# A change to a kernel

A Trainium2 kernel in raw Bass. Each change is traced through the code before it is run; then its result is given, and at the end why.

## The inputs

From the reference program:

~~~python
D_MODEL = 1024
BATCH = 1
SEQ = 256
DEPTH = 1
D_MIX = D_MODEL
HG_WIDTH = D_MIX // 2
HG_DK = 128
HG_DV = 128
HG_HEADS = HG_WIDTH // HG_DV
HG_CHUNK = 64
NSA_WIDTH = D_MIX - HG_WIDTH
NSA_DH = 64
NSA_HEADS = NSA_WIDTH // NSA_DH
NSA_KV_HEADS = 2
NSA_GROUP = NSA_HEADS // NSA_KV_HEADS
CMP_LEN = 32
CMP_STRIDE = 16
SLC_LEN = 64
SLC_TOPK = 16
WIN = 512
Q_BLOCK = 128
PLE_DIM = 256
PEER_HEADS = 8
PEER_NKEYS = 128
PEER_N = PEER_NKEYS * PEER_NKEYS
PEER_DKEY = 256
PEER_TOPK = 16
PEER_TOKEN_BLOCK = 128
EPS = 1e-6
KV_WIDTH = NSA_KV_HEADS * NSA_DH
SPLIT_SIZES = (HG_WIDTH, HG_WIDTH, HG_WIDTH, HG_WIDTH, NSA_WIDTH,
               KV_WIDTH, KV_WIDTH, KV_WIDTH, KV_WIDTH, KV_WIDTH, KV_WIDTH, 3 * NSA_HEADS)
SPLIT_POINTS = tuple(int(v) for v in np.cumsum(SPLIT_SIZES)[:-1])
D_IN = int(sum(SPLIT_SIZES))
DEPTH_2 = 2
GRID_W = 64
CTX_LEN = 256
N_MIXERS = 4
HEAD_DIM = 64
ROPE_THETA = 10000.0
NA_HEADS = 16
NA_WIN_H = 8
NA_WIN_W = 16
GQA_HEADS = 16
SWA_HEADS = 16
def setup_inputs(seed=0):
    out = dict(first_inputs(seed))
    for name, value in second_inputs(seed + 1).items():
        if name != "x":
            out[name + "_2"] = value
    return out
def setup_inputs(seed=0):
    import zlib
    import numpy as np
    out = dict(_drawn_inputs(seed))
    spreads = {}
    factors = {'hg_lb_logits': 5.987,
     'hg_out_norm': 4.235,
     'nsa_q_norm': 3.884,
     'nsa_k_norm': 4.191,
     'cmp_pe': 2.918,
     'nsa_out_norm': 3.095,
     'ffn_norm': 2.823,
     'ple_gate_norm': 8.0,
     'ada_b_2': 3.045,
     'norm_mix_2': 8.0,
     'norm_ffn_2': 8.0,
     'norm_final_2': 2.718,
     'na_rpb_2': 8.0,
     'gqa_q_gain_2': 8.0,
     'gqa_k_gain_2': 8.0}
    for name, (base, spread) in spreads.items():
        noise = np.random.default_rng([zlib.crc32(name.encode()), seed]).standard_normal(out[name].shape)
        drawn = base * np.exp(spread * noise) if base else spread * noise
        out[name] = __import__('jax').numpy.asarray(drawn.astype(out[name].dtype))
    for name, factor in factors.items():
        out[name] = (out[name] * factor).astype(out[name].dtype)
    return out
~~~

## The kernel

This version passes the check below. Parts that the changes do not touch are left out, as marked.

~~~python
from contextlib import ExitStack
import numpy as np
import concourse.bass as bass
from concourse import mybir
F32 = mybir.dt.float32
F32R = mybir.dt.float32r
I32 = mybir.dt.int32
U32 = mybir.dt.uint32
ACT = mybir.ActivationFunctionType
ALU = mybir.AluOpType
AX = mybir.AxisListType
P = 128
D = 1024
C = D // P
T = 256
TB = T // P
TC = 256
# ... lines 18 to 24 left out
CMP_LEN, CMP_STRIDE = 32, 16
N_CMP = (T - CMP_LEN) // CMP_STRIDE + 1
# ... lines 27 to 31 left out
HEADS, DH = 16, 64
# ... lines 33 to 36 left out
N_MOD = 6
LAYERS = 2
# ... lines 39 to 46 stand in the diff
NSA_ORDER = [h for c in range(NSA_G) for h in (c, NSA_G + c)]
GQA_ORDER = [h for k in (0, 2) for c in range(4) for h in (4 * k + c, 4 * k + 4 + c)]
# ... lines 49 to 85 left out
    half = DH // 2
    inv = (1.0 / (np.float32(ROPE_THETA) ** (np.arange(0, half, 2, dtype=np.float32) / np.float32(half)))).astype(np.float32)
# ... lines 88 to 90 left out
    t["cos"] = np.tile(np.cos(ang), (2, 1))
    t["sin"] = np.tile(np.sin(ang), (2, 1))
# ... lines 93 to 97 left out
    def __init__(self, handle):
        self.h, self.base = handle, 0
    def at(self, n):
        return self.base + n
    def advance(self, n):
        self.base += n
def build(nc, dr):
    ctx = ExitStack()
    with ctx:
        def sem(name):
            return ctx.enter_context(nc.semaphore(name))
        def signal(name):
            return Signal(sem(name))
# ... lines 111 to 119 left out
        eps = ctx.enter_context(nc.sbuf_tensor("eps", [P, 1], F32))
        mod = ctx.enter_context(nc.sbuf_tensor("mod", [P, LAYERS, N_MOD * C, 2], F32))
        gs1 = ctx.enter_context(nc.sbuf_tensor("gs1", [P, LAYERS, C, 2], F32))
        gs2 = ctx.enter_context(nc.sbuf_tensor("gs2", [P, LAYERS, C, 2], F32))
        tokens = ctx.enter_context(ExitStack())
        hT = tokens.enter_context(nc.sbuf_tensor("hT", [P, C, T], F32, side="right"))
        ps = ctx.enter_context(nc.psum_tensor("ps", [P, 8, 512], F32))
        def v(name, i=0, n=1):
            return vec[:, VEC_AT[name] + i:VEC_AT[name] + i + n]
        def k(name, a=0, b=None):
            w = dict(CONSTS)[name]
            return kon[:, CONST_AT[name] + a:CONST_AT[name] + (w if b is None else b)]
# ... lines 132 to 136 left out
        dve_evacuated = signal("dve_evacuated")
        squares_done = signal("squares_done")
        sums_done = signal("sums_done")
        root_done = signal("root_done")
        rstd_done = signal("rstd_done")
        scaled_done = signal("scaled_done")
        rounded_done = signal("rounded_done")
# ... lines 144 to 149 stand in the diff
        count = {True: 0, False: 0}
# ... lines 151 to 161 left out
        def add_lot():
            lot = len(at_ada)
# ... lines 164 to 169 stand in the diff
        add_lot()
        add_lot()
        at_wout = add_pieces("w_out_t")
# ... lines 173 to 178 left out
        at_plew = add_pieces("ple_gate_t")
        at_qkv = [None] * LAYERS
        at_o = [None] * LAYERS
# ... lines 182 to 220 left out
        class Parted:
            def __init__(self, src, parts, chunks):
                self.src, self.parts, self.chunks = src, parts, chunks
            def buffers(self, own):
                pass
            def act(self, act, before):
                for c in range(self.chunks):
                    before(c)
                    act.activation(self.parts[0][:, c, :], self.src[:, c, :], ACT.Copy).then_inc(rounded_done.h, 1)
            def pe(self, pe):
                pass
            def dve(self, dve, before):
                for c in range(self.chunks):
                    before(c)
                    dve.wait_ge(rounded_done.h, rounded_done.at(c + 1))
                    dve.tensor_tensor(self.parts[1][:, c, :], self.src[:, c, :], self.parts[0][:, c, :].bitcast(F32),
                                      ALU.subtract).then_inc(parted_done.h, 1)
            def end(self):
# ... lines 239 to 263 stand in the diff
                    act.activation(self.rstd[:, :], self.root[:, :], ACT.Exp, scale=-0.5).then_inc(rstd_done.h, 1)
                if self.parts:
                    for c in range(C):
                        before(c)
                        act.wait_ge(scaled_done.h, scaled_done.at(c + 1))
                        for s in range(self.segs):
                            t = self.segment(s)
                            kind, add = (ACT.Copy, {}) if self.shift is None else (ACT.Identity, {"bias": self.shift(c, s)})
# ... lines 272 to 287 stand in the diff
                        dve.wait_ge(squares_done.h, squares_done.at(c))
                        dve.wait_ge(dve_squares.h, dve_squares.at(c))
# ... lines 290 to 294 left out
                for c in range(C + 1):
# ... lines 296 to 301 left out
                    if self.parts and c >= 1:
                        before(c - 1)
                        dve.wait_ge(rounded_done.h, rounded_done.at(c))
                        for s in range(self.segs):
# ... lines 306 to 309 left out
                            else:
                                ins = dve.scalar_tensor_tensor(out=low, in0=x[:, c - 1, t], scalar=self.shift(c - 1, s), in1=high,
# ... lines 312 to 320 stand in the diff
        def products(pe, place, stationary, moving, start, stop):
            (wh, wl), (xh, xl) = stationary, moving
# ... lines 323 to 329 stand in the diff
                for j in jobs:
# ... lines 331 to 343 left out
            with ExitStack() as own, nc.Block() as block:
# ... lines 345 to 347 left out
                def _(sp):
                    if sync:
                        sync(sp)
                    loads(sp, at + RAW)
                @block.tensor
                def _(pe):
# ... lines 354 to 357 left out
                    for t, (n_pc, per, width, jobs) in enumerate(tiles):
# ... lines 359 to 367 left out
                        for g in range(g0, g0 + n_pc):
# ... lines 369 to 371 left out
                            for i in range(per):
# ... lines 373 to 376 left out
                                for j, (kind, a, b, _, _) in enumerate(jobs):
                                    if kind == "wide":
                                        w, y = [v_[:, i, a:a + P] for v_ in wp], [v_[:, c, b] for v_ in x]
                                    else:
# ... lines 381 to 386 stand in the diff
                        g0, _ = spans[t]
                        act.wait_ge(piece_used, pieces[g0 + tiles[t][0] - 1][3] + 1)
# ... lines 389 to 394 stand in the diff
                        before.act(act, lambda c: [split_hi(act, g) for g in of_first(c)])
# ... lines 396 to 405 left out
                def _(dve):
# ... lines 407 to 416 left out
                    for t, (n_pc, _, _, _) in enumerate(tiles):
                        for i in range(n_pc):
                            if spans[t][0] + i >= split_upto[0] and not (before and t == 0):
                                split_lo(dve, spans[t][0] + i)
                            if t >= 1 and i == min(1, n_pc - 1):
# ... lines 422 to 433 stand in the diff
            return [(4, 2, 512, [("wide", j * P, slice(x0, x0 + w), *out(4 * t + j)) for j in range(4)]) for t in range(n // 4)]
        def copied(n, dst, scale=None):
            if n % 2 == 0:
                return (lambda act, place: act.activation(dst, place, ACT.Copy, scale=1.0 if scale is None else scale)), None
            if scale is None:
                return None, lambda dve, place: dve.tensor_copy(dst, place)
            return None, lambda dve, place: dve.tensor_scalar(dst, place, scale, None, ALU.mult)
        def head_norm_stage(x, n, gain, lot=None, logs=False):
# ... lines 442 to 448 left out
                def _(sp):
                    if lot is not None:
                        loads(sp, lot_end(lot) + RAW)
# ... lines 452 to 463 left out
                def _(pe):
                    pe.wait_ge(squares_done.h, squares_done.at(1))
                    for g in range(groups):
                        mm = pe.matmul(ps[:, g, :], k("ones64"), sq[:, g * 512:g * 512 + 512], start=True, stop=True)
                    mm.then_inc(sums_done.h, 1)
                    if lot is not None:
                        ada_lot_pe(pe, lot, 4)
                @block.vector
                def _(dve):
                    if not logs:
                        dve.wait_ge(root_done.h, root_done.at(1))
                        dve.reciprocal(flat_rstd, sq[:, :]).then_inc(rstd_done.h, 1)
                    dve.wait_ge(rstd_done.h, rstd_done.at(1))
                    for c in range(n):
                        dve.scalar_tensor_tensor(out=x[:, c, :], in0=x[:, c, :], scalar=gain(c), in1=rstd[:, c, :],
                                                 op0=ALU.mult, op1=ALU.mult)
# ... lines 480 to 488 left out
        def lot_end(lot):
            a, b = lot_tiles(lot)
            return at_ada[lot] + 4 * (b - a)
# ... lines 492 to 524 left out
        def ada_lot_pe(pe, lot, bank0):
            for t in range(*lot_tiles(lot)):
                ada_tile_pe(pe, t, lot, bank0)
        def ada_lot_act(act, lot, bank0):
            for t in range(*lot_tiles(lot)):
                ada_tile_act(act, t, lot, bank0)
# ... lines 531 to 535 left out
        aH = [mixer.enter_context(nc.sbuf_tensor(n, [P, C, T], F32R)) for n in ("aT_hi", "aT_lo")]
# ... lines 537 to 541 left out
        mixT = mb("mixT", [P, C, T])
# ... lines 543 to 549 left out
            def _(sp):
                sp.dma_start(hT[:, :, :], dr["x_t"]).then_inc(start_loaded, 16)
                sp.dma_start(vec[:, :], dr["vecs"]).then_inc(start_loaded, 16)
                sp.dma_start(kon[:, :], dr["consts"]).then_inc(start_loaded, 16)
                loads(sp, RAW)
                sp.dma_start(mkon[:, :], dr["mix_consts"]).then_inc(mix_loaded, 16)
                sp.dma_start(cmp_pe[:, :, :], dr["cmp_pe_t"]).then_inc(mix_loaded, 16)
                sp.dma_start(cmp_w2[:, :, :], dr["cmp_w2_t"]).then_inc(mix_loaded, 16)
            @block.vector
            def _(dve):
                dve.memset(eps[:, :], EPS)
                dve.wait_ge(start_loaded, 48)
# ... lines 562 to 569 left out
        with ExitStack() as own, nc.Block() as block:
            def ob(name, shape):
                return own.enter_context(nc.sbuf_tensor(name, shape, F32))
# ... lines 573 to 588 left out
            def _(act):
# ... lines 590 to 608 left out
                for b in range(TB):
                    act.wait_ge(hg_pe, 8 + b)
                    act.activation(osq[:, b, :], ps[:, b, :], ACT.Square).then_inc(hg_act, 1)
# ... lines 612 to 617 stand in the diff
                dve.tensor_scalar(v("gqa_q"), v("gqa_q"), DH ** -0.5, None, ALU.mult)
# ... lines 619 to 662 left out
                for b in range(TB):
                    for h in range(4):
                        o = slice(h * P, h * P + P)
                        dve.scalar_tensor_tensor(out=on[:, h, b * P:b * P + P], in0=ps[:, b, o], scalar=v("hg_out", h), in1=rstd[:, b, o],
                                                 op0=ALU.mult, op1=ALU.mult).then_inc(hg_dve, 1)
                dve.wait_ge(hg_dve, 37)
# ... lines 669 to 675 stand in the diff
                ada_lot_pe(pe, HG_LOT, 4)
# ... lines 677 to 696 left out
                for b in range(TB):
# ... lines 698 to 707 left out
                    mm.then_inc(hg_pe, 1)
                pe.wait_ge(hg_act, 13)
# ... lines 710 to 716 stand in the diff
        gates = mb("gates", [P, TB, 3 * NSA_HEADS])
        cmp_act, cmp_dve, cmp_pe_step = sem("cmp_act_step"), sem("cmp_dve_step"), sem("cmp_pe_step")
        with ExitStack() as own, nc.Block() as block:
            win = own.enter_context(nc.sbuf_tensor("win", [P, 2, CMP_LEN, N_CMP], F32))
# ... lines 721 to 726 left out
            def _(sp):
                loads(sp, lot_end(CMP_LOT) + RAW)
# ... lines 729 to 783 left out
        scores_done, biased, max_done = signal("scores_done"), signal("biased"), signal("max_done")
        exp_done, probs_done, turned = signal("exp_done"), signal("probs_done"), signal("turned")
        turned_out, attended, attended_out = signal("turned_out"), signal("attended"), signal("attended_out")
        probs_link, output_hi = signal("probs_link"), signal("output_hi")
        with ExitStack() as own, nc.Block() as block:
            def ob(name, shape):
                return own.enter_context(nc.sbuf_tensor(name, shape, F32))
# ... lines 791 to 901 left out
        for s, n in ((scores_done, 1), (biased, 2), (max_done, 1), (exp_done, 3), (probs_link, 4), (probs_done, 1),
                     (turned, 1), (turned_out, 1), (attended, 1), (attended_out, 1)):
            s.advance(n * N)
# ... lines 905 to 916 stand in the diff
            def ob(name, shape, dt=F32):
# ... lines 918 to 924 stand in the diff
# ... lines 925 to 936 left out
                def _(sp):
                    loads(sp, at_experts + RAW)
# ... lines 939 to 1215 left out
        split_upto[0] = after_experts + len(ahead(after_experts))
# ... lines 1217 to 1223 stand in the diff
            ada_row.append(own.enter_context(nc.sbuf_tensor("ada_row2", [2, 2, 512], F32, side="right")))
# ... lines 1225 to 1227 left out
            p_loaded, ple_step = sem("p_loaded"), sem("ple_step")
# ... lines 1229 to 1234 stand in the diff
                    Parted.act(self, act, before)
            product_stage(at_plep, pH, [(1, 2, 512, [("wide", j * P, slice(0, T), *copied(j, emb[:, 4 * t + j, :])) for j in range(4)])
                                        for t in range(2)], before=Embedded(pT_in, pH, 2), lot=PLE_LOT, sync=load_streams)
            def gated(n):
                def add(dve, place):
                    dve.tensor_tensor(sg[:, n, :], sg[:, n, :], emb[:, n, :], ALU.mult).then_inc(ple_step, 1)
# ... lines 1241 to 1269 stand in the diff
                        if i < N:
# ... lines 1271 to 1274 left out
                        if 0 <= i - 3 < N:
                            u = i - 3
# ... lines 1277 to 1283 stand in the diff
                            u = i - 5
                            _, _, _, values, half, _ = units[u]
# ... lines 1286 to 1294 stand in the diff
                    if bias_loaded:
                        dve.wait_ge(bias_loaded, 16)
                    for i in range(N + 6):
# ... lines 1298 to 1306 left out
                        if 0 <= i - 2 < N:
                            u, at = i - 2, (i - 2) % DEEP
# ... lines 1309 to 1315 stand in the diff
                            dve.wait_ge(output_hi.h, output_hi.at(u + 1))
                            dve.tensor_tensor(place[1], ps[64 * half:64 * half + 64, 4 + u % 2, 0:P], place[0].bitcast(F32), ALU.subtract).then_inc(attended_out.h, 1)
                @block.scalar
                def _(act):
                    for i in range(N + 6):
# ... lines 1321 to 1325 left out
                        if i < N:
# ... lines 1327 to 1344 stand in the diff
                    o = h2[:, n, s * T:s * T + T]
# ... lines 1346 to 1355 stand in the diff
                def activated(t, j):
# ... lines 1357 to 1368 left out
                with nc.Block() as block:
# ... lines 1370 to 1372 left out
                    def _(sp):
                        loads(sp, g0 + FC + RAW)
                    @block.tensor
                    def _(pe):
                        for f in range(FC):
                            n_ = pieces[g0 + f][3]
                            pe.wait_ge(lo_done, n_ + 1)
                            for n in range(C):
# ... lines 1381 to 1400 stand in the diff
            qT, kT, vt = ob("na_q", [P, C, TT]), ob("na_k", [P, C, TT]), ob("na_v", [P, TT // P, D])
            bias = ob("na_bias", [P, HEADS, TB, T])
            oT = x2H
            bias_loaded = sem("bias_loaded")
# ... lines 1405 to 1411 stand in the diff
                half, c = h % 2, h // 2
                r = slice(64 * half, 64 * half + 64)
                for qb in range(TB):
                    q0 = qb * P
                    units.append((qT[r, c, q0:q0 + P], kT[r, c, :], bias[:, h, qb, :], [vt[:, j, h * DH:h * DH + DH] for j in range(4)],
                                  half, [y[r, c, q0:q0 + P] for y in oT]))
# ... lines 1418 to 1458 stand in the diff
                for half in range(2):
                    r, kv = slice(64 * half, 64 * half + 64), 2 * (c // 4) + half
                    for qb in range(TB):
# ... lines 1462 to 1488 stand in the diff
    return a.reshape(-1, P).T
# ... lines 1490 to 1497 left out
    consts, mix_consts, rope = const_tables()
# ... lines 1499 to 1502 left out
    nsa, gqa = _heads(NSA_ORDER), _heads(GQA_ORDER)
# ... lines 1504 to 1554 left out
            "ada_b": _column(f["ada_b_2"].reshape(-1)), "gqa_q": np.tile(f["gqa_q_gain_2"][0], 2)[:, None],
            "gqa_k": np.tile(f["gqa_k_gain_2"][0], 2)[:, None],
# ... lines 1557 to 1563 left out
    arrays, dr = {}, {}
# ... lines 1565 to 1568 left out
        dr[name] = [given(f"{name}_{i}", x) for i, x in enumerate(a)] if isinstance(a, list) else given(name, a)
    dr["out_t"] = nc.dram_tensor("out_t", (P, C, T), F32, kind="ExternalOutput").ap()
# ... lines 1571 to 1573 left out
~~~

## The check

Each version is built for the chip and then run in the instruction-level simulator with its race detector on. The run must end, and the outputs must be finite and agree with the reference within bounds. A version can fail by a data race, a semaphore race, a deadlock, NaN or inf, wrong values, a read of memory that it has not written, or a refusal by the build. The simulator fills memory that was never written with NaN and refuses most reads of bytes that still belong to an earlier tile.

## Change 1, to the kernel above

~~~diff
--- before.py
+++ after.py
@@ -39,8 +39,8 @@
 ROPE_THETA = 10000.0
 TT = T + TC
 ADA_TILES = LAYERS * N_MOD * D // 512
-ADA = (3, 5, 7, 8, 22, ADA_TILES)
-HG_LOT, QK_LOT, CMP_LOT, OUT_LOT, TOP_LOT, PLE_LOT = range(len(ADA))
+ADA = (3, 5, 7, 9, 10, 22, ADA_TILES)
+HG_LOT, HG_END_LOT, QK_LOT, CMP_LOT, OUT_LOT, TOP_LOT, PLE_LOT = range(len(ADA))
 PIECE = 1024
 RAW = 4
 SPLIT = 3
@@ -144,6 +144,8 @@
         parted_done = signal("parted_done")
         dve_squares = signal("dve_squares")
         pairs_done = signal("pairs_done")
+        early_squares = signal("early_squares")
+        early_sums = signal("early_sums")
         ada_out = signal("ada_out")
         out_stored = sem("out_stored")
         pieces = []
@@ -164,6 +166,7 @@
             at_ada.append(add_pieces("ada_t", False, 4 * ADA[lot - 1] if lot else 0, 4 * ADA[lot]))
         top_pe = sem("top_pe_step")
         at_in = add_pieces("w_in_t")
+        add_lot()
         add_lot()
         add_lot()
         at_cmp = add_pieces("cmp_w1_t", split=False)
@@ -239,25 +242,40 @@
                 rounded_done.advance(self.chunks)
                 parted_done.advance(self.chunks)
         class Norm:
-            def __init__(self, src, n, gain, shift=None, segs=1, parts=None, dst=None, first=None, logs=False):
+            def __init__(self, src, n, gain, shift=None, segs=1, parts=None, dst=None, logs=False, early=False):
                 self.src, self.n, self.gain, self.shift, self.segs = src, n, gain, shift, segs
-                self.parts, self.x, self.first, self.logs = parts, dst, first, logs
+                self.parts, self.x, self.logs, self.early = parts, dst, logs, early
             def buffers(self, own):
                 def ob(name, shape):
                     return own.enter_context(nc.sbuf_tensor(numbered(name), shape, F32))
                 self.rstd = ob("rstd", [P, self.n])
                 self.root = self.rstd if self.logs else ob("root", [P, self.n])
+                self.idle = ob("table_load", [P, 1])
                 if self.x is None:
                     self.x = ob("normed", [P, C, self.n])
             def segment(self, s):
                 w = self.n // self.segs
                 return slice(s * w, s * w + w)
+            def squares(self, act, a, b):
+                for c in range(a, b):
+                    act.wait_ge(dve_evacuated.h, dve_evacuated.at(c + 1))
+                    act.activation(self.x[:, c, :], self.src[:, c, :], ACT.Square).then_inc(early_squares.h, 1)
+            def sums(self, pe):
+                for c in range(C):
+                    pe.wait_ge(early_squares.h, early_squares.at(c + 1))
+                    mm = pe.matmul(ps[:, 0, 0:self.n], k("ones"), self.x[:, c, :], start=(c == 0), stop=(c == C - 1))
+                mm.then_inc(early_sums.h, 1)
+            def end_early(self):
+                early_squares.advance(C)
+                early_sums.advance(1)
             def act(self, act, before):
                 x, half = self.x, C // 2
-                for c in range(half):
-                    act.activation(x[:, c, :], self.src[:, c, :], ACT.Square).then_inc(squares_done.h, 1)
-                act.wait_ge(sums_done.h, sums_done.at(1))
-                act.activation(self.root[:, :], ps[:, 7, 0:self.n], ACT.Ln if self.logs else ACT.Sqrt,
+                if not self.early:
+                    for c in range(half):
+                        act.activation(x[:, c, :], self.src[:, c, :], ACT.Square).then_inc(squares_done.h, 1)
+                    act.activation(self.idle[:, :], eps[:, :], ACT.Ln if self.logs else ACT.Sqrt)
+                    act.wait_ge(sums_done.h, sums_done.at(1))
+                act.activation(self.root[:, :], ps[:, 0, 0:self.n], ACT.Ln if self.logs else ACT.Sqrt,
                                bias=eps[:, :], scale=1.0 / D).then_inc(root_done.h, 1)
                 if self.logs:
                     act.wait_ge(root_done.h, root_done.at(1))
@@ -272,16 +290,16 @@
                             ins = act.activation(self.parts[0][:, c, t], x[:, c, t], kind, **add)
                         ins.then_inc(rounded_done.h, 1)
             def pe(self, pe):
+                if self.early:
+                    return
                 half = C // 2
                 for c in range(half):
                     pe.wait_ge(pairs_done.h, pairs_done.at(c + 1))
-                    mm = pe.matmul(ps[:, 7, 0:self.n], k("ones"), self.x[:, half + c, :], start=(c == 0), stop=(c == half - 1))
+                    mm = pe.matmul(ps[:, 0, 0:self.n], k("ones"), self.x[:, half + c, :], start=(c == 0), stop=(c == half - 1))
                 mm.then_inc(sums_done.h, 1)
             def dve(self, dve, before):
                 x, half = self.x, C // 2
-                if self.first:
-                    self.first(dve)
-                for c in range(half + 1):
+                for c in range(0 if self.early else half + 1):
                     if c < half:
                         dve.tensor_tensor(x[:, half + c, :], self.src[:, half + c, :], self.src[:, half + c, :], ALU.mult).then_inc(dve_squares.h, 1)
                     if c >= 1:
@@ -312,9 +330,11 @@
                                                                op0=ALU.add, op1=ALU.subtract)
                         ins.then_inc(parted_done.h, 1)
             def end(self):
-                for s, n in ((squares_done, C // 2), (dve_squares, C // 2), (pairs_done, C // 2), (sums_done, 1), (root_done, 1),
-                             (rstd_done, 1), (scaled_done, C)):
+                for s, n in ((root_done, 1), (rstd_done, 1), (scaled_done, C)):
                     s.advance(n)
+                if not self.early:
+                    for s, n in ((squares_done, C // 2), (dve_squares, C // 2), (pairs_done, C // 2), (sums_done, 1)):
+                        s.advance(n)
                 if self.parts:
                     rounded_done.advance(C)
                     parted_done.advance(C)
@@ -323,7 +343,7 @@
             pe.matmul(place, wh, xh, start=start, stop=False)
             pe.matmul(place, wh, xl, start=False, stop=False)
             return pe.matmul(place, wl, xh, start=False, stop=stop)
-        def product_stage(first, x, tiles, before=None, lot=None, sync=None):
+        def product_stage(first, x, tiles, before=None, lot=None, sync=None, then=None, last=None):
             at, a_n, d_n, spans = first, 0, 0, []
             for n_pc, per, width, jobs in tiles:
                 outs = []
@@ -381,6 +401,8 @@
                                         w, y = [v_[:, c, b:b + P] for v_ in x], [v_[:, i, a] for v_ in wp]
                                     mm = products(pe, place(t, j), w, y, first_c, last_c)
                             mm.then_inc(piece_used, 1)
+                    if then:
+                        then.sums(pe)
                 @block.scalar
                 def _(act):
                     def take_out(t):
@@ -389,6 +411,8 @@
                         for j, job in enumerate(tiles[t][3]):
                             if job[3] is not None:
                                 job[3](act, place(t, j)).then_inc(act_evacuated.h, 1)
+                        if then:
+                            then.squares(act, 4 * t, 4 * t + 4)
                     if lot is not None:
                         ada_lot_act(act, lot, 4)
                     if before:
@@ -422,12 +446,16 @@
                                 take_out(t - 1)
                     for g in after:
                         split_lo(dve, g)
+                    if last:
+                        last(dve)
                     take_out(len(tiles) - 1)
             split_upto[0] = at + len(after)
             act_evacuated.advance(a_n)
             dve_evacuated.advance(d_n)
             if before:
                 before.end()
+            if then:
+                then.end_early()
             if lot is not None:
                 ada_out.advance(1)
         def wide_tiles(n, w, out, x0=0):
@@ -612,6 +640,7 @@
                 act.wait_ge(hg_pe, 10)
                 act.activation(osq[:, :, :].rearrange("p b n -> p (b n)"), ps[:, 2:4, :].rearrange("p b n -> p (b n)"),
                                ACT.Sqrt, bias=eps[:, :], scale=1.0 / P).then_inc(hg_act, 1)
+                ada_lot_act(act, HG_END_LOT, 4)
             @block.vector
             def _(dve):
                 dve.tensor_scalar(v("nsa_q"), v("nsa_q"), NSA_DH ** -0.5, None, ALU.mult)
@@ -669,7 +698,7 @@
                 dve.tensor_tensor(mixT[:, 0:4, :].rearrange("p h t -> p (h t)"), fl(on), fl(gate), ALU.mult)
             @block.sync
             def _(sp):
-                loads(sp, lot_end(HG_LOT) + RAW)
+                loads(sp, lot_end(HG_END_LOT) + RAW)
             @block.tensor
             def _(pe):
                 pe.wait_ge(hg_cond, 1)
@@ -710,7 +739,8 @@
                 for b in range(TB):
                     mm = pe.matmul(ps[:, 2 + b, :], k("ones"), osq[:, b, :], start=True, stop=True)
                 mm.then_inc(hg_pe, 1)
-        ada_out.advance(1)
+                ada_lot_pe(pe, HG_END_LOT, 4)
+        ada_out.advance(2)
         head_norm_stage(nqk, 6, lambda c: v("nsa_q") if c < 4 else v("nsa_k", c - 3), lot=QK_LOT)
         kcn = mb("kcn", [P, N_CMP])
         vcs = mb("vcs", [N_CMP, P])
@@ -905,12 +935,14 @@
         head_norm_stage(mixT[:, 4:8, :], 4, lambda c: v("nsa_out", c), lot=OUT_LOT)
         def add_to_tokens(n):
             return None, lambda dve, place: dve.tensor_tensor(hT[:, n, :], hT[:, n, :], place, ALU.add)
-        product_stage(at_wout, aH, wide_tiles(C, T, add_to_tokens), before=Parted(mixT, aH, C))
+        x_space = ctx.enter_context(ExitStack())
+        ffn_norm = Norm(hT, T, lambda c, s: v("ffn_norm", c), dst=x_space.enter_context(nc.sbuf_tensor("x_ffn", [P, C, T], F32, side="right")), early=True)
+        product_stage(at_wout, aH, wide_tiles(C, T, add_to_tokens), before=Parted(mixT, aH, C), then=ffn_norm)
         mixer.close()
         peer = ctx.enter_context(ExitStack())
         def pb(name, shape, dt=F32):
             return peer.enter_context(nc.sbuf_tensor(name, shape, dt))
-        xH = [pb(n, [P, C, T], F32R) for n in ("xT_hi", "xT_lo")]
+        ffn_norm.parts = xH = [pb(n, [P, C, T], F32R) for n in ("xT_hi", "xT_lo")]
         keyT, wT = pb("keyT", [P, 2, T]), pb("wT", [P, T])
         top_act, top_dve, sel_step = sem("top_act_step"), sem("top_dve_step"), sem("sel_step")
         with ExitStack() as own:
@@ -918,7 +950,8 @@
                 return own.enter_context(nc.sbuf_tensor(name, shape, dt))
             qT = ob("qT", [P, PK_SETS, T])
             product_stage(at_wq, xH, wide_tiles(PK_SETS, T, lambda j: copied(j, qT[:, j, :])),
-                          before=Norm(hT, T, lambda c, s: v("ffn_norm", c), parts=xH))
+                          before=ffn_norm)
+            x_space.close()
             ks = ob("key_scores", [P, TB, PK_SETS, PK_KEYS])
             top_s = ob("top_s", [P, TB, PK_HEADS, 2, PK_TOP])
             top_i = ob("top_i", [P, TB, PK_HEADS, 2, PK_TOP], U32)
@@ -1217,7 +1250,22 @@
         peer.close()
         h2 = ctx.enter_context(nc.sbuf_tensor("h2", [P, C, TT], F32))
         x2H = [ctx.enter_context(nc.sbuf_tensor(n, [P, C, TT], F32R)) for n in ("x2_hi", "x2_lo")]
+        x2 = ctx.enter_context(nc.sbuf_tensor("x2", [P, C, TT], F32))
         ctx_loaded, mod_step = sem("ctx_loaded"), sem("mod_step")
+        def mix_norm(i):
+            return Norm(h2, TT, lambda c, s: gs1[:, i, c, s:s + 1], lambda c, s: mod[:, i, c, s:s + 1], segs=2, parts=x2H, dst=x2,
+                        logs=True, early=True)
+        def ffn_norm_of(i, w):
+            return Norm(h2[:, :, 0:w], w, lambda c, s: gs2[:, i, c, s:s + 1], lambda c, s: mod[:, i, 3 * C + c, s:s + 1],
+                        segs=w // T, parts=[y[:, :, 0:w] for y in x2H], dst=x2[:, :, 0:w], logs=True, early=True)
+        def finish_modulations(dve):
+            every = mod[:, :, :, :].rearrange("p l j s -> p (l j) s")
+            dve.tensor_tensor(every, every, v("ada_b", 0, LAYERS * N_MOD * C).unsqueeze(2).broadcast_to([P, LAYERS * N_MOD * C, 2]), ALU.add).then_inc(mod_step, 1)
+            dve.wait_ge(mod_step, 1)
+            for i in range(LAYERS):
+                for g, name, at in ((gs1, "mix2", C), (gs2, "ffn2", 4 * C)):
+                    dve.scalar_tensor_tensor(out=g[:, i, :, :], in0=mod[:, i, at:at + C, :], scalar=1.0,
+                                             in1=v(name, i * C, C).unsqueeze(2).broadcast_to([P, C, 2]), op0=ALU.add, op1=ALU.mult)
         with ExitStack() as own:
             def ob(name, shape, dt=F32):
                 return own.enter_context(nc.sbuf_tensor(name, shape, dt))
@@ -1229,6 +1277,7 @@
             def load_streams(sp):
                 sp.dma_start(pT_in[:, :, :], dr["p_t"]).then_inc(p_loaded, 16)
                 sp.dma_start(h2[:, :, T:TT], dr["ctx_t"]).then_inc(ctx_loaded, 16)
+                sp.wait_ge(ctx_loaded, 16)
             class Embedded(Parted):
                 def act(self, act, before):
                     act.wait_ge(p_loaded, 16)
@@ -1241,29 +1290,24 @@
                     dve.wait_ge(ple_step, n + 1)
                     return dve.tensor_tensor(h2[:, n, 0:T], hT[:, n, :], sg[:, n, :], ALU.add)
                 return (lambda act, place: act.activation(sg[:, n, :], place, ACT.Sigmoid)), add
-            product_stage(at_plew, xgH, wide_tiles(C, T, gated), before=Norm(hT, T, lambda c, s: v("ple_norm", c), parts=xgH, logs=True))
+            mix0_norm = mix_norm(0)
+            product_stage(at_plew, xgH, wide_tiles(C, T, gated), before=Norm(hT, T, lambda c, s: v("ple_norm", c), parts=xgH, logs=True),
+                          then=mix0_norm, last=finish_modulations)
         tokens.close()
-        def finish_modulations(dve):
-            dve.wait_ge(ctx_loaded, 16)
-            every = mod[:, :, :, :].rearrange("p l j s -> p (l j) s")
-            dve.tensor_tensor(every, every, v("ada_b", 0, LAYERS * N_MOD * C).unsqueeze(2).broadcast_to([P, LAYERS * N_MOD * C, 2]), ALU.add).then_inc(mod_step, 1)
-            dve.wait_ge(mod_step, 1)
-            for i in range(LAYERS):
-                for g, name, at in ((gs1, "mix2", C), (gs2, "ffn2", 4 * C)):
-                    dve.scalar_tensor_tensor(out=g[:, i, :, :], in0=mod[:, i, at:at + C, :], scalar=1.0,
-                                             in1=v(name, i * C, C).unsqueeze(2).broadcast_to([P, C, 2]), op0=ALU.add, op1=ALU.mult).then_inc(mod_step, 1)
-            dve.wait_ge(mod_step, 1 + 2 * LAYERS)
-        def attention(units, nk, name, bias_loaded=None):
-            N, KB = len(units), nk // P
+        def attention(units, name, bias_loaded=None):
+            N, N_BIAS = len(units), sum(u[2] is not None for u in units)
+            WIDE = max(u[1].shape[-1] for u in units)
             DEEP, BANKS = 5, (0, 1, 6, 7)
             with ExitStack() as own, nc.Block() as block:
-                pr = own.enter_context(nc.sbuf_tensor(name + "_pr", [P, DEEP, nk], F32))
+                pr = own.enter_context(nc.sbuf_tensor(name + "_pr", [P, DEEP, WIDE], F32))
                 nm = own.enter_context(nc.sbuf_tensor(name + "_nm", [P, DEEP], F32))
                 sums = own.enter_context(nc.sbuf_tensor(name + "_sums", [P, DEEP], F32))
                 inv = own.enter_context(nc.sbuf_tensor(name + "_inv", [P, DEEP], F32))
-                pT = own.enter_context(nc.sbuf_tensor(name + "_pT", [P, 2, nk], F32))
+                pT = own.enter_context(nc.sbuf_tensor(name + "_pT", [P, 2, WIDE], F32))
+                def nk(u):
+                    return units[u][1].shape[-1]
                 def scores(i):
-                    return ps[:, BANKS[i % len(BANKS)], 0:nk]
+                    return ps[:, BANKS[i % len(BANKS)], 0:nk(i)]
                 @block.tensor
                 def _(pe):
                     for i in range(N + 5):
@@ -1277,7 +1321,7 @@
                             pe.wait_ge(probs_done.h, probs_done.at(u + 1))
                             if u >= 2:
                                 pe.wait_ge(turned_out.h, turned_out.at(u - 1))
-                            for j in range(KB):
+                            for j in range(nk(u) // P):
                                 mm = pe.transpose(ps[:, 2 + u % 2, j * P:j * P + P], pr[:, u % DEEP, j * P:j * P + P], k("ident"))
                             mm.then_inc(turned.h, 1)
                         if 0 <= i - 5 < N:
@@ -1286,9 +1330,9 @@
                             pe.wait_ge(turned_out.h, turned_out.at(u + 1))
                             if u >= 2:
                                 pe.wait_ge(attended_out.h, attended_out.at(u - 1))
-                            for j in range(KB):
+                            for j in range(nk(u) // P):
                                 mm = pe.matmul(ps[64 * half:64 * half + 64, 4 + u % 2, 0:P], values[j], pT[:, u % 2, j * P:j * P + P],
-                                               start=(j == 0), stop=(j == KB - 1))
+                                               start=(j == 0), stop=(j == nk(u) // P - 1))
                             mm.then_inc(attended.h, 1)
                 @block.vector
                 def _(dve):
@@ -1309,7 +1353,7 @@
                             dve.wait_ge(exp_done.h, exp_done.at(u + 1))
                             dve.reciprocal(inv[:, at:at + 1], sums[:, at:at + 1]).then_inc(probs_link.h, 1)
                             dve.wait_ge(probs_link.h, probs_link.at(u + 1))
-                            dve.tensor_scalar(pr[:, at, :], pr[:, at, :], inv[:, at:at + 1], None, ALU.mult).then_inc(probs_done.h, 1)
+                            dve.tensor_scalar(pr[:, at, 0:nk(u)], pr[:, at, 0:nk(u)], inv[:, at:at + 1], None, ALU.mult).then_inc(probs_done.h, 1)
                         if 0 <= i - 6 < N:
                             u = i - 6
                             _, _, _, _, half, place = units[u]
@@ -1327,18 +1371,17 @@
                             act.wait_ge(max_done.h, max_done.at(i + 1))
                             if i >= DEEP:
                                 act.wait_ge(turned.h, turned.at(i - DEEP + 1))
-                            act.activation(pr[:, i % DEEP, :], scores(i), ACT.Exp, bias=nm[:, i % DEEP:i % DEEP + 1],
+                            act.activation(pr[:, i % DEEP, 0:nk(i)], scores(i), ACT.Exp, bias=nm[:, i % DEEP:i % DEEP + 1],
                                            accum_out=sums[:, i % DEEP:i % DEEP + 1]).then_inc(exp_done.h, 1)
                         if 0 <= i - 4 < N:
                             u = i - 4
                             act.wait_ge(turned.h, turned.at(u + 1))
                             if u >= 2:
                                 act.wait_ge(attended.h, attended.at(u - 1))
-                            act.activation(pT[:, u % 2, :], ps[:, 2 + u % 2, 0:nk], ACT.Copy).then_inc(turned_out.h, 1)
+                            act.activation(pT[:, u % 2, 0:nk(u)], ps[:, 2 + u % 2, 0:nk(u)], ACT.Copy).then_inc(turned_out.h, 1)
             for s in (scores_done, max_done, exp_done, probs_link, probs_done, turned, turned_out, attended, output_hi, attended_out):
                 s.advance(N)
-            if units[0][2] is not None:
-                biased.advance(N)
+            biased.advance(N_BIAS)
         def add_gated(i, n, at, w):
             def go(dve, place):
                 for s in range(w // T):
@@ -1346,10 +1389,8 @@
                     ins = dve.scalar_tensor_tensor(out=o, in0=place[:, s * T:s * T + T], scalar=mod[:, i, at + n, s:s + 1], in1=o, op0=ALU.mult, op1=ALU.add)
                 return ins
             return None, go
-        def feed_forward(i, w):
+        def feed_forward(i, w, norm, then):
             parts = [y[:, :, 0:w] for y in x2H]
-            norm = Norm(h2[:, :, 0:w], w, lambda c, s: gs2[:, i, c, s:s + 1], lambda c, s: mod[:, i, 3 * C + c, s:s + 1],
-                        segs=w // T, parts=parts, logs=True)
             with ExitStack() as own:
                 hid = [own.enter_context(nc.sbuf_tensor(f"ffn_{n}{i}", [P, FC, w], F32R)) for n in ("hi", "lo")]
                 tmp = own.enter_context(nc.sbuf_tensor(f"ffn_tmp{i}", [P, 4, w], F32))
@@ -1381,20 +1422,22 @@
                                 mm = products(pe, ps[:, n, 0:w], [y[:, n_ % SPLIT, n * P:n * P + P] for y in (whi, wlo)],
                                               [y[:, f, :] for y in hid], f == 0, f == FC - 1)
                             mm.then_inc(piece_used, 1)
+                        then.sums(pe)
                     @block.scalar
                     def _(act):
                         for g in range(max(g0, split_upto[0]), g0 + FC + len(after)):
                             split_hi(act, g)
+                        then.squares(act, 0, C)
                     @block.vector
                     def _(dve):
                         for g in range(max(g0, split_upto[0]), g0 + FC + len(after)):
                             split_lo(dve, g)
                         dve.wait_ge(piece_used, pieces[g0 + FC - 1][3] + 1)
                         for n in range(C):
-                            add_gated(i, n, 5 * C, w)[1](dve, ps[:, n, 0:w])
+                            add_gated(i, n, 5 * C, w)[1](dve, ps[:, n, 0:w]).then_inc(dve_evacuated.h, 1)
+                dve_evacuated.advance(C)
+                then.end_early()
                 split_upto[0] = g0 + FC + len(after)
-        def mix_norm(i, first=None):
-            return Norm(h2, TT, lambda c, s: gs1[:, i, c, s:s + 1], lambda c, s: mod[:, i, c, s:s + 1], segs=2, parts=x2H, first=first, logs=True)
         with ExitStack() as own:
             def ob(name, shape):
                 return own.enter_context(nc.sbuf_tensor(name, shape, F32))
@@ -1405,7 +1448,7 @@
             product_stage(at_qkv[0], x2H,
                           wide_tiles(C, TT, lambda n: copied(n, qT[:, n, :], DH ** -0.5)) + wide_tiles(C, TT, lambda n: copied(n, kT[:, n, :]))
                           + [(4, 2, 512, [("tall", slice(0, 512), b * P, *copied(b, vt[:, b, n * 512:n * 512 + 512])) for b in range(TT // P)])
-                             for n in range(2)], before=mix_norm(0, finish_modulations),
+                             for n in range(2)], before=mix0_norm,
                           sync=lambda sp: sp.dma_start(bias[:, :, :, :], dr["na_bias_t"]).then_inc(bias_loaded, 16))
             units, ctx_units = [], []
             for h in range(HEADS):
@@ -1418,41 +1461,78 @@
                     q0 += T
                     ctx_units.append((qT[r, c, q0:q0 + P], kT[r, c, T:TT], None, [vt[:, j, h * DH:h * DH + DH] for j in (2, 3)],
                                       half, [y[r, c, q0:q0 + P] for y in oT]))
-            attention(units, TT, "na", bias_loaded)
-            attention(ctx_units, TC, "nactx")
-            product_stage(at_o[0], oT, wide_tiles(C, TT, lambda n: add_gated(0, n, 2 * C, TT)))
-        feed_forward(0, TT)
+            attention(units + ctx_units, "na", bias_loaded)
+            ffn0_norm = ffn_norm_of(0, TT)
+            product_stage(at_o[0], oT, wide_tiles(C, TT, lambda n: add_gated(0, n, 2 * C, TT)), then=ffn0_norm)
+        mix1_norm = mix_norm(1)
+        feed_forward(0, TT, ffn0_norm, mix1_norm)
         with ExitStack() as own:
             def ob(name, shape):
                 return own.enter_context(nc.sbuf_tensor(name, shape, F32))
             qT, kT, vt = ob("gqa_q", [P, C, T]), ob("gqa_k", [P, 2, TT]), ob("gqa_v", [P, TT // P, GQA_KV * DH])
             rope = ob("rope", [P, 2, T])
-            rot = ob("rot", [P, C + 2, T])
-            rope_loaded, swap_done, rope_step, rope_pool = sem("rope_loaded"), sem("swap_done"), sem("rope_step"), sem("rope_pool")
+            rope_loaded, swap_done, rope_step = sem("rope_loaded"), sem("swap_done"), sem("rope_step")
             product_stage(at_qkv[1], x2H, wide_tiles(C, T, lambda n: copied(n, qT[:, n, :])) + [
                 (2, 4, 256, [("wide", n * P, slice(0, TT), *copied(n, kT[:, n, :])) for n in range(2)]),
-                (2, 4, 256, [("tall", slice(0, 256), b * P, *copied(b, vt[:, b, :])) for b in range(TT // P)])], before=mix_norm(1),
+                (2, 4, 256, [("tall", slice(0, 256), b * P, *copied(b, vt[:, b, :])) for b in range(TT // P)])], before=mix1_norm,
                           sync=lambda sp: sp.dma_start(rope[:, :, :].rearrange("p a t -> p (a t)"), dr["rope_consts"]).then_inc(rope_loaded, 16))
-            head_norm_stage(qT, C, lambda c: v("gqa_q"), logs=True)
-            head_norm_stage(kT[:, :, :].rearrange("p c (s t) -> p (c s) t", t=T), 4, lambda c: v("gqa_k"), logs=True)
-            with nc.Block() as block:
-                parts = [qT[:, c, :] for c in range(C)] + [kT[:, c, 0:T] for c in range(2)]
+            groups = [(kT[:, c, :], kT[:, c:c + 1, 0:T], "gqa_k") for c in range(2)]
+            groups += [(qT[:, c:c + 2, :].rearrange("p c t -> p (c t)"), qT[:, c:c + 2, :], "gqa_q") for c in range(0, C, 2)]
+            NG = len(groups)
+            with ExitStack() as inner, nc.Block() as block:
+                def ib(name, n):
+                    return inner.enter_context(nc.sbuf_tensor(name, [P, n, 512], F32))
+                sq, logs, rstd, rot = ib("gqa_squares", 3), ib("gqa_logs", 2), ib("gqa_rstd", 2), ib("rot", 2)
+                gq_square, gq_sum, gq_log, gq_rstd, gq_normed = (sem(n) for n in ("gq_square", "gq_sum", "gq_log", "gq_rstd", "gq_normed"))
+                def tokens_of(n):
+                    return groups[n][1].shape[1] * T
+                @block.scalar
+                def _(act):
+                    for i in range(NG + 1):
+                        if i < NG:
+                            if i >= 3:
+                                act.wait_ge(gq_sum, i - 2)
+                            act.activation(sq[:, i % 3, :], groups[i][0], ACT.Square).then_inc(gq_square, 1)
+                        if i >= 1:
+                            n = i - 1
+                            act.wait_ge(gq_sum, n + 1)
+                            act.activation(logs[:, n % 2, :], ps[:, n % 2, :], ACT.Ln, bias=eps[:, :], scale=1.0 / DH).then_inc(gq_log, 1)
+                            if n >= 2:
+                                act.wait_ge(gq_normed, n - 1)
+                            act.wait_ge(gq_log, n + 1)
+                            act.activation(rstd[:, n % 2, :], logs[:, n % 2, :], ACT.Exp, scale=-0.5).then_inc(gq_rstd, 1)
                 @block.tensor
                 def _(pe):
-                    for n, x in enumerate(parts):
-                        if n >= 8:
-                            pe.wait_ge(rope_step, 2 * (n - 8) + 1)
-                        pe.matmul(ps[:, n % 8, 0:T], k("swap"), x, start=True, stop=True).then_inc(swap_done, 1)
+                    for i in range(NG + 2):
+                        if i < NG:
+                            pe.wait_ge(gq_square, i + 1)
+                            if i >= 2:
+                                pe.wait_ge(gq_log, i - 1)
+                            pe.matmul(ps[:, i % 2, :], k("ones64"), sq[:, i % 3, :], start=True, stop=True).then_inc(gq_sum, 1)
+                        if i >= 2:
+                            n = i - 2
+                            pe.wait_ge(gq_normed, n + 1)
+                            if n >= 2:
+                                pe.wait_ge(rope_step, 2 * (n - 2) + 1)
+                            pe.matmul(ps[:, 2 + n % 2, 0:tokens_of(n)], k("swap"), groups[n][1], start=True, stop=True).then_inc(swap_done, 1)
                 @block.vector
                 def _(dve):
                     dve.wait_ge(rope_loaded, 16)
-                    for n, x in enumerate(parts):
-                        dve.wait_ge(swap_done, n + 1)
-                        dve.tensor_tensor(rot[:, n, :], ps[:, n % 8, 0:T], rope[:, 1, :], ALU.mult).then_inc(rope_step, 1)
-                        dve.tensor_tensor(x, x, rope[:, 0, :], ALU.mult).then_inc(rope_step, 1)
-                    for n, x in enumerate(parts):
-                        dve.wait_ge(rope_step, 2 * n + 2)
-                        dve.tensor_tensor(x, x, rot[:, n, :], ALU.add)
+                    for i in range(NG + 1):
+                        if i < NG:
+                            x, _, gain = groups[i]
+                            dve.wait_ge(gq_rstd, i + 1)
+                            dve.scalar_tensor_tensor(out=x, in0=x, scalar=v(gain), in1=rstd[:, i % 2, :], op0=ALU.mult, op1=ALU.mult).then_inc(gq_normed, 1)
+                        if i >= 1:
+                            n = i - 1
+                            x, w = groups[n][1], groups[n][1].shape[1]
+                            cos, sin = (rope[:, j:j + 1, :].broadcast_to([P, w, T]) for j in range(2))
+                            turned_ = rot[:, n % 2, 0:w * T].rearrange("p (c t) -> p c t", t=T)
+                            dve.wait_ge(swap_done, n + 1)
+                            dve.tensor_tensor(turned_, ps[:, 2 + n % 2, 0:w * T].rearrange("p (c t) -> p c t", t=T), sin, ALU.mult).then_inc(rope_step, 1)
+                            dve.tensor_tensor(x, x, cos, ALU.mult).then_inc(rope_step, 1)
+                            dve.wait_ge(rope_step, 2 * n + 2)
+                            dve.tensor_tensor(x, x, turned_, ALU.add)
             units = []
             oT = x2H
             for c in range(C):
@@ -1462,27 +1542,26 @@
                         q0 = qb * P
                         units.append((qT[r, c, q0:q0 + P], kT[r, c // 4, :], None, [vt[:, j, kv * DH:kv * DH + DH] for j in range(4)],
                                       half, [y[r, c, q0:q0 + P] for y in oT]))
-            attention(units, TT, "gqa")
-            product_stage(at_o[1], oT, wide_tiles(C, T, lambda n: add_gated(1, n, 2 * C, T)))
-        feed_forward(1, T)
-        result = ctx.enter_context(nc.sbuf_tensor("result", [P, C, T], F32))
+            attention(units, "gqa")
+            ffn1_norm = ffn_norm_of(1, T)
+            product_stage(at_o[1], oT, wide_tiles(C, T, lambda n: add_gated(1, n, 2 * C, T)), then=ffn1_norm)
+        final_norm = Norm(h2[:, :, 0:T], T, lambda c, s: v("final", c), dst=x2[:, :, 0:T], logs=True, early=True)
+        feed_forward(1, T, ffn1_norm, final_norm)
         with ExitStack() as own, nc.Block() as block:
-            norm = Norm(h2[:, :, 0:T], T, lambda c, s: v("final", c), dst=result, logs=True)
-            norm.buffers(own)
+            final_norm.buffers(own)
             @block.scalar
             def _(act):
-                norm.act(act, None)
-            @block.tensor
-            def _(pe):
-                norm.pe(pe)
+                final_norm.act(act, None)
             @block.vector
             def _(dve):
-                norm.dve(dve, None)
+                final_norm.dve(dve, None)
             @block.sync
             def _(sp):
-                sp.wait_ge(scaled_done.h, scaled_done.at(C))
-                sp.dma_start(dr["out_t"], result[:, :, :]).then_inc(out_stored, 16)
-                sp.wait_ge(out_stored, 16)
+                for part in range(2):
+                    c = slice(part * C // 2, part * C // 2 + C // 2)
+                    sp.wait_ge(scaled_done.h, scaled_done.at(c.stop))
+                    sp.dma_start(dr["out_t"][:, c, :], x2[:, c, 0:T]).then_inc(out_stored, 16)
+                sp.wait_ge(out_stored, 32)
 def _feature_major(a):
     return np.ascontiguousarray(a.T.reshape(-1, P, a.shape[0]).transpose(1, 0, 2))
 def _column(a):
~~~

### Trace

1. Hunks in order.
- Lots: `ADA` becomes (3, 5, 7, 9, 10, 22, 24), with a third `add_lot()` before `at_cmp`.
- `Norm`: sum bank 7 becomes 0; an early mode squares on ACT and sums on PE in the preceding block; `idle` is added.
- `product_stage`: `then` and `last` hooks.
- HG block: `HG_END_LOT` on ACT and PE, bank0 4; `ada_out.advance(2)`.
- w_out and w_q stages: `x_ffn` on the right side, 8 KiB.
- `x2`, 16 KiB; `finish_modulations` runs earlier; `ctx_loaded` is waited on SP.
- `attention`: one call with mixed key widths. `feed_forward`: evacuation increments and early sums.
- GQA: new pipeline over banks 0 to 3. Final store in two halves.

2. Lots. Tiles are HG 0-3, HG_END 3-5, QK 5-7, CMP 7-9, OUT 9-10, TOP 10-22, PLE 22-24. Additions give three lots before `at_cmp`, two before `at_wout`, and the rest in omitted lines. Piece order matches use order. SP loads to `lot_end(HG_END_LOT) + RAW`, and that lot's pieces are consumed in the same block. `ada_out` advances once per lot elsewhere, so 2 for two lots is consistent. Its internal waits, and whatever last used banks 4 and up in the HG block, are omitted. TOP shrinks from 14 tiles to 12; its placement is omitted too.

3. Can ACT and DVE deadlock in `then.squares`? ACT take_out(0) waits `dve_evacuated.at(1)` to `.at(4)`. DVE reaches take_out(0) in tile 1 at i = 1, after `split_lo` of pieces 0 and 1, which need ACT's `split_hi`. ACT's position for take_out is in omitted lines; if it mirrors DVE's, both pieces are rounded before the wait. PE's sums follow all of its tiles, so nothing in the stage waits on them. For the last tile, ACT waits for counts 5 to 8, which DVE gives after the `after` splits and `last(dve)`; those need no square. The printed lines contain no cycle.

4. Bank 0 in early sums. The c = 0 matmul with start=True clears bank 0's `has_written` bits and overwrites `ps[:, 0, 0:self.n]`. It waits `early_squares.at(1)`, which waits `dve_evacuated.at(1)`. In a two-tile stage job 0 sits in the first group of four banks, with tile 1 in the other. In `feed_forward`, n = 0 is `ps[:, 0, 0:w]` and its last segment's instruction carries the increment. VectorE is a strict FIFO, so the first segment's read has preceded it. DVE then reads banks 1 to 7 while PE writes bank 0, which is no collision.

5. Does bank 0 survive until `root`? Each early norm is the `before` of the next product stage, or the final block. No block between them uses PSUM: w_out to w_q, ple to qkv0, o to FFN, FFN to qkv1, FFN to final. Inside the next stage PE's first product needs rounded x, which ACT makes after reading bank 0. The end of the preceding `nc.Block()` orders the sums before the read, as `early_sums` has no waiter. For the non-early ple norm, `sums_done` is waited on and the stage has no lot.

6. Who writes the inputs of `mix0_norm`'s squares? `h2[:, n, 0:T]` comes from the DVE add, whose returned instruction increments `dve_evacuated`. `h2[:, :, T:TT]` comes from the DMA, and `sp.wait_ge(ctx_loaded, 16)` stands in the previous stage's block. All 16 increments mean the data has landed, so both halves are ready.

7. `finish_modulations` as `last`: it reads `mod`, whose PLE lot is filled one stage earlier. The `mod_step` wait of 1 orders the bias add before gs1 and gs2. The dropped final wait covered only their readers, which are now in the next block.

8. `x2` reuse. Squares for ffn0 are written in the o-projection, after mix0's scaled x was consumed in qkv0. mix1's go in FFN's second block, after ffn0's use in the first. final uses 0:T likewise. Only one owner is live at a time. Space: `x2` takes the place of a 16 KiB `normed` in the TT-wide stages. In the ple stage a rough sum of named buffers is about 160 KiB, against roughly 208 usable. `x_ffn` closes before `tokens`; whether `mixer` holds right-side tensors beneath it is not printed.

9. Attention. 32 biased units come first, then 32 without, so `biased.at(i + 1)` for i < 32 matches `N_BIAS` = 32. Unit 31 has 512 keys, four transposes and four values. Unit 32 has 256 keys, two transposes, and values (2, 3). `pr`, `pT` and `scores` are sliced by `nk(u)`, so unit 32 takes no stale columns from unit 27 in slot 2. The biased branch is omitted; a per-unit test is needed there and cannot be seen.

10. GQA, NG = 6. Trip 0: square 0, sum 0 into bank 0. Trip 3: ACT waits `gq_sum` 1, freeing sq[0]; PE waits `gq_log` 2, so Ln 1 has left bank 1. Swap 1 goes to bank 3 after `gq_normed` 2. For n = 2, swap waits `rope_step` 1, so the product out of bank 2 is done. Exp 2 waits `gq_normed` 1, freeing rstd[0]. Last: PE i = 7 does swap 5, and DVE i = 6 ropes group 5.

11. Is there a cycle there? DVE at i = n + 1 waits swap n. That is at PE i = n + 2, behind sum n + 2, which needs square n + 2 and Ln n. Square n + 2 precedes Ln n + 1 on ACT and needs only sum n - 1. Exp n + 1 needs norm n - 1, already done. No wait points back.

12. Same-engine hazards. `x * cos` reads the normed x after `swap_done`, which PE gave after `gq_normed`. The final add waits `rope_step` 2n + 2. logs[n % 2] is rewritten after Exp n - 2: sum n followed square n, which FIFO ACT issued after that Exp. The k groups normalise 512 columns and rope 0:256, as before.

13. Operand shapes. Swap's moving operand is [P, 2, 256] against a [P, 512] output: equal element counts, one bank, contiguous. The Trainium skill does not say whether the builder wants equal ranks. DVE's operands are rearranged to matching [P, w, T].

14. Output. Part 0 waits `scaled_done.at(4)` and stores chunks 0:4; part 1 waits at(8). Two DMAs bring `out_stored` to 32, and only the full total is waited for.

15. No fault follows from the printed lines. The riskiest new access is PE's early sum into bank 0 while evacuation continues; `act.wait_ge(dve_evacuated.h, dve_evacuated.at(c + 1))` closes it. What remains includes the omitted ada and bias code and the 3-D moving operand. The forecast is a pass.

Verdict before the run: it passes the check (chance of passing: 76 in 100).

### Result

The version passed the check.

## Why change 1 passed

A near version failed with a data race:

~~~text
RaceCondition: Single-core race (core 0)
WRITE(x2) without proper synchronization with prior op READ(x2) which is PE instruction #8471, but this WRITE is only synchronized with PE instructions through #8466.
Prior Instruction I-8758 :  PE Matmult wait:S[squares_done]>=19 out=[dt.float32@ps_set:[[4096, 128], [1, 512]]] in=[dt.float32@x2_set+2048:[[4096, 128], [1, 512]], dt.float32@kon_set+128:[[640, 128], [1, 128]]] start_tensor_calc=False stop_tensor_calc=False tile_size=(128, 128) tile_position=(0, 0) 
[cut]
~~~

From that version to this one:

~~~diff
--- before.py
+++ after.py
@@ -145,4 +145,6 @@
         dve_squares = signal("dve_squares")
         pairs_done = signal("pairs_done")
+        early_squares = signal("early_squares")
+        early_sums = signal("early_sums")
         ada_out = signal("ada_out")
         out_stored = sem("out_stored")
@@ -258,13 +260,13 @@
                 for c in range(a, b):
                     act.wait_ge(dve_evacuated.h, dve_evacuated.at(c + 1))
-                    act.activation(self.x[:, c, :], self.src[:, c, :], ACT.Square).then_inc(squares_done.h, 1)
+                    act.activation(self.x[:, c, :], self.src[:, c, :], ACT.Square).then_inc(early_squares.h, 1)
             def sums(self, pe):
                 for c in range(C):
-                    pe.wait_ge(squares_done.h, squares_done.at(c + 1))
+                    pe.wait_ge(early_squares.h, early_squares.at(c + 1))
                     mm = pe.matmul(ps[:, 0, 0:self.n], k("ones"), self.x[:, c, :], start=(c == 0), stop=(c == C - 1))
-                mm.then_inc(sums_done.h, 1)
+                mm.then_inc(early_sums.h, 1)
             def end_early(self):
-                squares_done.advance(C)
-                sums_done.advance(1)
+                early_squares.advance(C)
+                early_sums.advance(1)
             def act(self, act, before):
                 x, half = self.x, C // 2
~~~

The riskiest place is the ple stage, where a non-early `Norm` is `before` and `mix0_norm` is `then` in one block. Both count squares before either base moves: `before.end()` and `then.end_early()` run only after the block.

In this version the early squares increment `early_squares`, and PE waits for `early_squares.at(c + 1)`. The ple norm counts on `squares_done`. An early sum therefore can read `x2[:, c, :]` only after its own square.

In the near version both used `squares_done`. The ple norm's four ACT squares alone raise it to base + 4, which meets the early waits `at(1)` to `at(4)`. The message fits. The PE matmul waits `S[squares_done]>=19` and reads `x2_set+2048`. The message's steps count elements (4096 is one partition row of `x2`, 8 × 512), and so by all signs does the offset, as in `kon_set+128`. 2048 is then chunk 4 (4 × 512), so 19 is `at(5)` with base 14. The ple norm's four squares bring the count to 18, and one early square, of chunk 0, brings it to 19. PE can read chunk 4 before it is squared. The unordered `WRITE(x2)` is likely that ACT square; the message does not name its chunk.

The deciding rule comes from the code and the message: where two users increment one semaphore before its base advances, one user's increments can meet a wait meant for the other's. The separate `early_sums` likewise keeps the early sum out of `sums_done`.

On a chip. No chip run of this version is shown, and a pass in the simulator leaves that open.

The trace in hindsight. The forecast was right, but the deciding point was not reached. Step 4 follows `early_squares.at(1)` back to `dve_evacuated.at(1)`, and step 5 notes that the ple norm waits on `sums_done`. Neither asks whether the `before` norm and the `then` norm of one stage share a counter, and step 15 names bank 0 as the main risk instead.

Steps 2, 3, 8 and 9 lean on left-out lines: the ada code, ACT's place for `take_out`, right-side space, and the biased branch. Step 13 left the 3-D moving operand open. The pass settles these for the build and the simulator.

To carry over. When a change lets two users of one semaphore run in the same block before its base advances, add up the increments of both and check whether one user's increments can meet the other's wait.
